# Two-layer block mixing RWKV, window attention, LRU and differential attention

A Trainium2 kernel in Tile, and a series of changes to it. Each change is traced through the code, then its result is given.

The kernel runs two layers over 640 tokens in five tiles of 128. Each layer multiplies the modulated input, kept as a high part self.hhi in HA and a low part self.hlo in HB, with weights that are loaded by DMA and split the same way, and three matmuls per chunk sum the products in PSUM. Four branches (RWKV at high priority, window attention, and the interleaved diff and lru generators) leave their results in self.mix; out_rest projects three of them into self.yo, out_rwkv adds the fourth, and post adds the residual and calls modulate, which writes self.hhi and self.hlo for the next layer. The large SBUF regions HA, HB, WP, WQ, ZA, K, KPP and F are tags with one slot each, and at() cuts views from the tile that new() entered last. Semaphores generated from each tile's access history order overlapping accesses, and a slot is released only after every access to its tile.

## The inputs

The reference program's inputs, by name, type and shape:

~~~text
x_prompt: float32 [1, 128, 1024]
x_sample: float32 [1, 512, 1024]
c: float32 [1, 1024]
cache_win_k: float32 [1, 2, 128, 2, 64]
cache_win_v: float32 [1, 2, 128, 2, 64]
cache_diff_k: float32 [1, 2, 128, 4, 2, 32]
cache_diff_v: float32 [1, 2, 128, 4, 64]
state_rwkv: float32 [1, 2, 2, 4, 64, 64]
state_lru: float32 [1, 2, 2, 256]
c_ctx: float32 [1024]
w_mod: float32 [2, 1024, 3072]
b_mod: float32 [2, 3072]
g_pre: float32 [2, 1024]
g_post: float32 [2, 1024]
w_in: float32 [2, 1024, 3456]
w_out: float32 [2, 1024, 1024]
rwkv_w0: float32 [2, 2, 256]
rwkv_w_up: float32 [2, 2, 64, 256]
rwkv_a0: float32 [2, 2, 256]
rwkv_a_up: float32 [2, 2, 64, 256]
rwkv_k_k: float32 [2, 256]
rwkv_k_a: float32 [2, 256]
rwkv_r_k: float32 [2, 4, 64]
rwkv_gn_g: float32 [2, 256]
rwkv_gn_b: float32 [2, 256]
win_sink: float32 [2, 4]
lru_conv_w: float32 [2, 4, 256]
lru_conv_b: float32 [2, 256]
lru_wa: float32 [2, 2, 4, 64, 64]
lru_ba: float32 [2, 2, 256]
lru_wx: float32 [2, 2, 4, 64, 64]
lru_bx: float32 [2, 2, 256]
lru_lambda: float32 [2, 2, 256]
diff_lambda: float32 [2, 4, 32]
diff_subln_g: float32 [2, 64]
~~~

## The kernel

This version passes the check below. Parts that the changes do not touch are left out, as marked.

~~~python
import itertools
import math
from contextlib import ExitStack, contextmanager
import numpy as np
import concourse.bass as bass
import concourse.tile as tile
from concourse import mybir
F32 = mybir.dt.float32
F32R = mybir.dt.float32r
I32 = mybir.dt.int32
AF = mybir.ActivationFunctionType
ALU = mybir.AluOpType
AX = mybir.AxisListType
PSUM = bass.MemoryType.PSUM
L = 2
D = 1024
T = 640
NT = 5
KC = 8
NCH = 10
EPS = 1e-6
C_ID = 0
C_AT = 128
C_WM = C_AT + 256
C_IND = C_WM + 256
C_SEL = C_IND + 2
C_C64 = C_SEL + 2
C_S64 = C_C64 + 256
C_C32 = C_S64 + 256
C_S32 = C_C32 + 128
C_EYE = C_S32 + 128
NCONST = C_EYE + 64
_o = 0
PCOL = {}
for _n, _w in [("gpre", 8), ("gpost", 8), ("bmod", 24), ("kk", 2), ("ka", 2), ("w0", 4), ("a0", 4), ("rk", 2),
               ("cw", 8), ("cb", 2), ("ba", 4), ("bx", 4), ("lam", 4), ("h0", 4), ("sub", 1),
               ("dl", 128), ("sink", 4)]:
    PCOL[_n] = _o
    _o += _w
NPAR = _o
DECAY = math.exp(-0.5)
U = 1280
SLOTS = {"HA": 4, "HB": 4, "WP": 3.2, "WQ": 3.2, "ZA": 4, "K": 4, "KPP": 0.2, "F": 14.2}
N_RAW = 2
RAW = 1024
f = lambda *us: tuple(("F", u) for u in us)
M_H = (("HA", 0), ("HB", 0))
M_WC = ((("WP", 0), ("WP", 1.6)), (("WQ", 0), ("WQ", 1.6)))
M_WF = ((("WP", 0), ("WP", 0.8)), (("WP", 1.6), ("WP", 2.4)))
M_SV, M_T1 = ("F", 0), f(13.2, 13.4, 13.6)
M_KF, M_RF, M_KK, M_WA = ("K", 0), ("K", 1), ("K", 2), ("K", 3)
M_TMO = 8
M_DQ = f(10, 11, 9)
M_ST = f(*(10 + 0.2 * k for k in range(10)))
M_LORA, M_SEG = ("F", 13.8), ("K", 3.5)
M_PT = (("ZA", 0), ("ZA", 0.5), ("ZA", 1), ("ZA", 1.5), ("ZA", 2), ("ZA", 2.5))
M_KR = (f(2, 3), f(4, 5))
M_AT = ("ZA", 0)
M_BKT = (f(4, 5), (("K", 0), ("K", 1)))
M_BK = (f(10, 11), f(6, 7))
M_KT = (("F", 6), ("K", 2))
M_X, M_IT, M_Z = (("F", 7), ("WQ", 2)), ((("KPP", 0), ("F", 7.8)), (("KPP", 0), ("WQ", 2.8))), (("F", 7), ("WQ", 2))
M_N = M_NT = f(12, 6)
M_NS, M_Y = (("WQ", 0), ("WQ", 2)), ("WQ", 1)
M_S, M_FIN = (("K", 2), ("K", 0)), ("K", 0.8)
M_SQ, M_GN, M_BON = ("WQ", 2), ("K", 2.4), ("WQ", 0)
M_MIX = (("K", 3), None, ("F", 12), ("F", 7))
M_EW = f(10, 10.4, 10.8, 11.2)
M_PK, M_CK, M_CKH, M_KPP = ("F", 13.2), ("WQ", 3), ("F", 13.95), ("KPP", 0)
M_QP, M_KP = (("ZA", 0), ("ZA", 2)), (("ZA", 1), ("ZA", 3))
M_E = (("K", 1), ("K", 1.5), ("F", 6), ("F", 6.5))
M_DSQ = ("F", 13.2)
M_CX, M_CV, M_LT, M_LH, M_LW = ("F", 2), ("F", 3.02), f(4.04, 4.54, 5.04) + (("K", 0),), ("K", 0.5), ("K", 2)
M_MS = ((("WQ", 0), ("WQ", 1)), (("HA", 0), ("HA", 1)), (("HA", 2), ("HA", 3)), (("HB", 0), ("HB", 1)))
M_WA_ = [("WP", 0), ("WP", 0.8), ("WP", 1.6), ("WP", 2.4), ("HB", 2), ("HB", 2.8)]
M_WB = [("ZA", 0), ("ZA", 0.8), ("ZA", 1.6), ("ZA", 2.4)]
M_YO = f(2, 2.8, 3.6, 4.4, 5.2)
M_GP = f(10, 11)
M_PX, M_HF = f(12, 12.8), f(8, 8.4, 9, 9.4)
M_X0, M_XN0, M_HF0, M_S80 = f(8, 8.8, 9.6, 10.4, 11.2), f(0, 0.8, 1.6, 2.4, 3.2), f(13, 13.4), f(12.8, 13.8)
M_MW0 = [("ZA", 0.8 * k) for k in range(5)] + [("K", 0.8 * k) for k in range(5)] + [("F", 4 + 0.8 * k) for k in range(5)]
del f
HP = 2000
E_BANKS = (6, 1), (2,), (7,)
CUT = 22
GATE = {0: (1, 0), 1: (1, 1), 2: (3, 0), 3: (3, 1), 6: (2, 0), 7: (2, 1), 13: (0, 0), 14: (0, 1)}
def _consts():
    c = np.zeros((128, NCONST), np.float32)
    c[:, C_ID:C_ID + 128] = np.eye(128, dtype=np.float32)
    s = (np.arange(128) % 64)[:, None]
    t = np.arange(64)[None]
    c[:, C_AT:C_AT + 256] = np.concatenate([s < t, s <= t, s > t, s >= t], 1)
    p = np.arange(128)
    c[:, C_WM:C_WM + 128] = np.where(p[None] >= p[:, None], 0.0, -1e30)
    c[:, C_WM + 128:C_WM + 256] = np.where(p[None] <= p[:, None], 0.0, -1e30)
    c[:, C_EYE:C_EYE + 64] = np.concatenate([np.eye(64), np.eye(64)], 0)
    c[:, C_IND] = p < 64
    c[:, C_IND + 1] = p >= 64
    for r in range(2):
        c[r::32, C_SEL + r] = 1.0
    tok = np.arange(512)
    pos = [(tok // 64).astype(np.float32), (tok % 64).astype(np.float32)]
    for dim, co, so in ((64, C_C64, C_S64), (32, C_C32, C_S32)):
        q = dim // 4
        inv = (np.float32(10000.0) ** (-np.arange(0, dim // 2, 2, dtype=np.float32) / np.float32(dim // 2))).astype(np.float32)
        cs, sn = [], []
        for ps in pos:
            ang = ps[:, None] * inv[None]
            cs += [np.cos(ang), np.cos(ang)]
            sn += [-np.sin(ang), np.sin(ang)]
        cs = np.concatenate(cs, 1).astype(np.float32)
        sn = np.concatenate(sn, 1).astype(np.float32)
        for i in range(4):
            c[:, co + i * dim:co + (i + 1) * dim] = cs[i * 128:(i + 1) * 128]
            c[:, so + i * dim:so + (i + 1) * dim] = sn[i * 128:(i + 1) * 128]
    return c
def _perm_gk(n0):
    i = np.arange(256).reshape(2, 2, 64)
    return n0 + i.transpose(1, 0, 2).reshape(-1)
TMC = 6
FMT = 15
def _col_order():
    r = np.arange
    ar, ak, av, wa, ag, bq, bk, bg, cx, cg, dq, dk, dv, dg = (
        0, 256, 512, 768, 896, 1152, 1408, 1664, 1920, 2176, 2432, 2688, 2944, 3200)
    tm = np.concatenate([r(bk, bk + 256), _perm_gk(bq), r(dk, dk + 256), r(dv, dv + 256), r(dq, dq + 256), r(av, av + 256)])
    fm = np.concatenate([_perm_gk(bg), r(dg, dg + 256), r(cx, cx + 256), r(cg, cg + 256),
                         r(ak, ak + 256), r(wa, wa + 128), r(ar, ar + 256), r(ag, ag + 256)])
    return tm, fm
def prepare(inp):
    f = lambda n: np.asarray(inp[n], np.float32)
    o = {}
    o["consts"] = _consts()
    o["x0"] = np.concatenate([f("x_sample")[0], f("x_prompt")[0]], 0)
    cc = np.stack([f("c")[0], f("c_ctx")], -1)
    o["cvec"] = np.ascontiguousarray(cc.reshape(KC, 128, 2).transpose(1, 0, 2))
    tm, fm = _col_order()
    w = f("w_in")
    def chunks(w, n):
        a = w.reshape(L, KC, 128, -1, n)
        return np.ascontiguousarray(a.transpose(0, 3, 2, 1, 4))
    o["w_tm"] = chunks(w[:, :, tm], 256)
    o["w_fm"] = chunks(w[:, :, fm], 128)
    rows = np.concatenate([np.arange(256), _perm_gk(256), np.arange(512, 1024)])
    o["w_o"] = chunks(f("w_out")[:, rows], 256)
    k = np.arange(D).reshape(KC, 1, 128)
    cols = np.concatenate([np.concatenate([k, D + k], 1).reshape(-1), 2 * D + np.arange(D)])
    o["w_m"] = chunks(f("w_mod")[:, :, cols], 256)
    par = np.zeros((L, 128, NPAR), np.float32)
    def put(n, a):
        par[:, :, PCOL[n]:PCOL[n] + a.shape[2]] = a
    fmv = lambda a: a.reshape(L, -1, 128).transpose(0, 2, 1)
    put("gpre", fmv(f("g_pre")))
    put("bmod", fmv(f("b_mod")))
    put("gpost", fmv(f("g_post")))
    put("kk", fmv(f("rwkv_k_k")))
    put("ka", fmv(f("rwkv_k_a")))
    put("w0", fmv(f("rwkv_w0").reshape(L, 512)))
    put("a0", fmv(f("rwkv_a0").reshape(L, 512)))
    put("rk", fmv(f("rwkv_r_k").reshape(L, 256)))
    put("cw", fmv(f("lru_conv_w").reshape(L, 1024)))
    put("cb", fmv(f("lru_conv_b")))
    put("ba", fmv(f("lru_ba").reshape(L, 512)))
    put("bx", fmv(f("lru_bx").reshape(L, 512)))
    put("lam", fmv(f("lru_lambda").reshape(L, 512)))
    put("h0", fmv(f("state_lru")[0].reshape(L, 512)))
    put("sub", np.tile(f("diff_subln_g"), (1, 2))[:, :, None])
    put("dl", np.broadcast_to(f("diff_lambda").reshape(L, 1, 128), (L, 128, 128)))
    sk = f("win_sink").reshape(L, 2, 2).transpose(0, 2, 1).reshape(L, 1, 4)
    put("sink", np.broadcast_to(sk, (L, 128, 4)))
    o["par"] = par
    o["rows"] = np.concatenate([f("rwkv_gn_g"), f("rwkv_gn_b")], 1)
    o["lora"] = np.ascontiguousarray(np.concatenate([f("rwkv_w_up"), f("rwkv_a_up")], 2).transpose(0, 2, 1, 3))
    lw = np.stack([f("lru_wa"), f("lru_wx")], 2)
    lw = lw.reshape(L, 2, 2, 2, 2, 64, 64).transpose(0, 4, 5, 1, 2, 3, 6)
    o["lruw"] = np.ascontiguousarray(lw.reshape(L, 128, 8, 64))
    st = f("state_rwkv")[0].reshape(L, 2, 2, 2, 64, 64)
    o["s0"] = np.ascontiguousarray(st.transpose(0, 3, 5, 1, 2, 4).reshape(L, 128, 4, 64))
    o["cwk"] = np.ascontiguousarray(f("cache_win_k")[0].reshape(L, 128, 128).transpose(0, 2, 1))
    o["cwv"] = np.ascontiguousarray(f("cache_win_v")[0].reshape(L, 128, 128))
    dk = f("cache_diff_k")[0].reshape(L, 128, 8, 32).transpose(0, 3, 2, 1)
    o["cdk"] = np.ascontiguousarray(np.concatenate([dk, dk, dk], 1))
    o["cdv"] = np.ascontiguousarray(f("cache_diff_v")[0].reshape(L, 128, 256))
    return o
OUTS = {"y": (T, D), "nwk": (L, 128, 128), "nwv": (L, 128, 128), "ndk": (L, 128, 256), "ndv": (L, 128, 256),
        "nsr": (L, 128, 4, 64), "nsl": (L, 128, 4)}
def finish(r):
    y = r["y"]
    sr = r["nsr"].reshape(L, 2, 64, 2, 2, 64).transpose(0, 3, 4, 1, 5, 2).reshape(1, L, 2, 4, 64, 64)
    sl = r["nsl"].reshape(L, 128, 2, 2).transpose(0, 2, 3, 1).reshape(1, L, 2, 256)
    c = np.ascontiguousarray
    return (c(y[512:])[None], c(y[:512])[None],
            r["nwk"].reshape(1, L, 128, 2, 64), r["nwv"].reshape(1, L, 128, 2, 64),
            r["ndk"].reshape(1, L, 128, 4, 2, 32), r["ndv"].reshape(1, L, 128, 4, 64), c(sr), c(sl))
class Net:
    def __init__(self, tc, es, I, O, dbg=None):
        self.tc, self.nc, self.I, self.O = tc, tc.nc, I, O
        self.dbg = dbg or {}
        nc = tc.nc
        self.V, self.A, self.G, self.P = nc.vector, nc.scalar, nc.gpsimd, nc.tensor
        self.pool = es.enter_context(tc.tile_pool(name="sb", bufs=1))
        self.ps = es.enter_context(tc.tile_pool(name="ps", bufs=1, space=PSUM))
        self.dram = es.enter_context(tc.tile_pool(name="dr", bufs=1, space=bass.MemoryType.DRAM))
        self.slots = {}
        self.banks = self.ps.tile([128, 8, 512], F32, name="banks")
        self.n = 0
        self.rot = {}
        self.sm_tag = "sm"
        self.t_banks = (4, 5)
    def sb(self, shape, tag, bufs=1, dt=F32):
        self.n += 1
        return self.pool.tile(list(shape), dt, tag=tag, bufs=bufs, name=f"{tag}_{self.n}")
    def new(self, *slots, dt=F32):
        for k in slots:
            self.n += 1
            self.slots[k] = dt, self.pool.tile([128, round(SLOTS[k] * U)], dt, tag=k, bufs=1, name=f"{k}_{self.n}")
    def at(self, place, shape, dt=F32):
        has, tile = self.slots[place[0]]
        o, n = round(place[1] * U), math.prod(shape[1:])
        assert o + n <= round(SLOTS[place[0]] * U), (place, shape)
        v = tile[0:shape[0], o:o + n]
        if dt != has:
            v = v.bitcast(dt)
        if len(shape) > 2:
            ax = "abcdef"[:len(shape) - 1]
            v = v.rearrange(f"p ({' '.join(ax)}) -> p {' '.join(ax)}", **dict(zip(ax, shape[1:])))
        return v
    def turn(self, key, places):
        k = self.rot.get(key, 0)
        self.rot[key] = k + 1
        return places[k % len(places)]
    def sm(self, shape, dt=F32):
        return self.sb(shape, self.sm_tag, 16 if self.sm_tag == "sm" else 12, dt)
    def psv(self, v, shape):
        v = v[0:shape[0], 0:math.prod(shape[1:])]
        if len(shape) > 2:
            ax = "abcdef"[:len(shape) - 1]
            v = v.rearrange(f"p ({' '.join(ax)}) -> p {' '.join(ax)}", **dict(zip(ax, shape[1:])))
        return v
    def bank(self, b, shape):
        return self.psv(self.banks[:, b, :], shape)
    def pair(self, b, shape=None):
        v = self.banks[:, b:b + 2, :]
        return v if shape is None else self.psv(v.rearrange("p a b -> p (a b)"), shape)
    def pg(self, shape):
        return self.bank(self.turn("g", (0, 1)), shape)
    def pt(self, shape):
        return self.bank(self.turn("t", self.t_banks), shape)
    def pr(self, shape):
        return self.bank(self.turn("r", self.r_banks), shape)
    def prp(self):
        return self.pair(self.turn("rp", self.r_pairs))
    def pp(self):
        return self.pair(self.turn("p", (4, 6)))
    def mm(self, out, lhsT, rhs, start=True, stop=True):
        self.P.matmul(out, lhsT, rhs, start=start, stop=stop)
    def dump(self, name, ap):
        if name in self.dbg:
            self.nc.sync.dma_start(self.dbg[name], ap)
    def rsqrt(self, out, x, scale, eps):
        V = self.V
# ... lines 262 to 277 left out
    def setup(self):
        nc, I = self.nc, self.I
        cv = self.sb([128, KC, 2], "cv")
        nc.sync.dma_start(cv, I["cvec"])
        self.c = self.sb([128, NCONST], "const")
        nc.sync.dma_start(self.c, I["consts"])
        self.ident = self.c[:, C_ID:C_ID + 128]
        self.cs = self.sb([128, KC, 32], "cs")
        self.G.memset(self.cs, 0.0)
        th = self.sb([128, KC, 2], "th")
        self.A.activation(th, cv, AF.Tanh, scale=0.5)
        h = self.sb([128, KC, 2], "th2")
        self.V.scalar_tensor_tensor(h, th, 1.0, cv, op0=ALU.add, op1=ALU.mult)
        self.V.tensor_scalar(self.cs[:, :, 0:2], h, 0.5, None, op0=ALU.mult)
        self.xd = self.dram.tile([T, D], F32, name="xd")
    def params(self, l):
        nc, I = self.nc, self.I
        p = self.sb([128, NPAR], "par", 2)
        nc.sync.dma_start(p, I["par"][l])
        return lambda n, j=0, w=1: p[:, PCOL[n] + j:PCOL[n] + j + w]
    def layer_weights(self, l):
        nc, I = self.nc, self.I
        self.lora = self.at(M_LORA, [128, 2, 256])
        nc.sync.dma_start(self.lora, I["lora"][l])
# ... lines 302 to 314 left out
    def mod_columns(self, s):
        ps = self.pg([128, 2, 2])
        for j in range(2):
            self.mm(ps[:, j, :], s[:, 128 * j:128 * j + 128], self.c[:, C_SEL:C_SEL + 2])
        return ps
    def modulation(self, l, par, start=False):
        V = self.V
        gmul, gadd = self.mod[l]
        for k in range(KC):
            self.mark("modulation")
            ps = self.mod_columns(self.mod_chunk(l, k, start))
            V.tensor_scalar(gadd[:, k, :], ps[:, 0, :], par("bmod", k), None, op0=ALU.add)
            t = self.sb([128, 2], "smm", 2)
            V.tensor_scalar(t, ps[:, 1, :], par("bmod", 8 + k), 1.0, op0=ALU.add, op1=ALU.add)
            V.tensor_scalar(gmul[:, k, :], t, par("gpre", k), None, op0=ALU.mult)
            yield
    def gates(self, l, par):
        gg = self.gg
        for i in range(4):
            self.mark("modulation")
            ps = self.mod_columns(self.mod_chunk(l, KC + i, False))
            for j in range(2):
                k = 2 * i + j
                self.V.tensor_scalar(gg[:, k, :], ps[:, j, :], par("bmod", 16 + k), par("gpost", k), op0=ALU.add, op1=ALU.mult)
            yield
    def mod_tiles(self, l):
        self.mod[l] = self.sb([128, KC, 2], "gmul", 2), self.sb([128, KC, 2], "gadd", 2)
    def gate_rows(self):
        self.gp = [self.at(u, [128, 1024]) for u in M_GP]
        for st in range(2):
            for q in range(2):
                ps = self.pg([128, 512])
                for k in range(4):
                    self.mm(ps[:, 128 * k:128 * k + 128], self.gg[:, 4 * q + k, st:st + 1].to_broadcast([128, 128]), self.ident)
                self.A.activation(self.gp[st][:, 512 * q:512 * q + 512], ps, AF.Copy)
    def norm(self, x, xn):
        ss = self.sm([128, 1])
        self.A.activation(xn, x, AF.Square, accum_out=ss)
        r = self.sm([128, 1])
        self.rsqrt(r, ss, 1.0 / D, EPS)
        self.V.tensor_scalar(xn, x, r, None, op0=ALU.mult)
    def modulate(self, i, xn, mod, places):
# ... lines 357 to 359 left out
        for q in range(2):
# ... lines 361 to 364 left out
            for k in range(4):
                kk = 4 * q + k
                self.A.activation(h[:, k, :], ps[:, k, :], AF.Identity,
                                  bias=gadd[:, kk, st:st + 1], scale=gmul[:, kk, st:st + 1])
            self.split(self.hhi[:, 4 * q:4 * q + 4, tk], self.hlo[:, 4 * q:4 * q + 4, tk], h)
    def split(self, hi, lo, x, eng=None):
        if eng == "act":
            self.A.activation(hi, x, AF.Copy)
        else:
            self.G.tensor_scalar(hi, x, 1.0, 0.0, op0=ALU.mult, op1=ALU.add)
        self.V.tensor_tensor(lo, x, hi.bitcast(F32), op=ALU.subtract)
    def raw(self):
        self.n += 1
        return self.pool.tile([128, RAW], F32, tag="raw", bufs=N_RAW, name=f"raw_{self.n}")
    def weight(self, pieces, hi, lo):
        for src, sel in pieces:
            k, n = src.shape[1:]
            w = self.raw()[:, 0:k * n].rearrange("p (k n) -> p k n", n=n)
            self.nc.sync.dma_start(w, src)
            self.split(sel(hi), sel(lo), w, "act")
        return hi, lo
    def w256(self, src):
        places = self.turn("wc", M_WC)
        if self.slots["WQ"][0] != F32R:
            places = M_WC[0]
        if isinstance(src, list):
            n = 128 * len(src)
            pieces = [(a, lambda t, j=j: t[:, :, 128 * j:128 * j + 128]) for j, a in enumerate(src)]
        else:
            n = 256
            pieces = [(src[:, 4 * j:4 * j + 4, :], lambda t, j=j: t[:, 4 * j:4 * j + 4, :]) for j in range(2)]
        return self.weight(pieces, *(self.at(u, [128, KC, n], F32R) for u in places))
    def w128(self, src):
        return self.weight([(src, lambda t: t)], *(self.at(u, [128, KC, 128], F32R) for u in self.turn("wf", M_WF)))
    def gemm_tm(self, ps, ahi, alo, w):
        hi, lo = w
        n = len(ahi)
        for k in range(n):
            self.mm(ps, ahi[k], hi[k], start=k == 0, stop=False)
            self.mm(ps, ahi[k], lo[k], start=False, stop=False)
            self.mm(ps, alo[k], hi[k], start=False, stop=k == n - 1)
    def gemm_fm(self, ps, w, j, half):
        hi, lo = w
        s = slice(320 * half, 320 * half + 320)
        c = slice(128 * j, 128 * j + 128)
        for k in range(KC):
            self.mm(ps, hi[:, k, c], self.hhi[:, k, s], start=k == 0, stop=False)
            self.mm(ps, hi[:, k, c], self.hlo[:, k, s], start=False, stop=False)
            self.mm(ps, lo[:, k, c], self.hhi[:, k, s], start=False, stop=k == KC - 1)
    def t1(self, shape):
        return self.at(self.turn("t1", M_T1), shape)
    def rope(self, E, dst, x, i, nh, dim, co, so):
        c = self.c
        cs = c[:, co + i * dim:co + (i + 1) * dim].unsqueeze(1).to_broadcast([128, nh, dim])
        sn = c[:, so + i * dim:so + (i + 1) * dim].rearrange("p (g t s) -> p g t s", g=2, t=2)
        t1 = dst.rearrange("p (h d) -> p h d", d=dim)
        t2 = self.t1([128, 2, nh, 2, dim // 4])
        E.tensor_tensor(t1, x.rearrange("p (h d) -> p h d", d=dim), cs, op=ALU.mult)
        xs = x.rearrange("p (h g t s) -> p t h g s", g=2, t=2, s=dim // 4)
        ds = dst.rearrange("p (h g t s) -> p t h g s", g=2, t=2, s=dim // 4)
        for t in range(2):
            E.tensor_tensor(t2[:, t], xs[:, 1 - t], sn[:, :, t, :].unsqueeze(1).to_broadcast([128, nh, 2, dim // 4]), op=ALU.mult)
            E.tensor_tensor(ds[:, t], ds[:, t], t2[:, t], op=ALU.add)
    def tm_alloc(self, l):
# ... lines 429 to 434 left out
        self.qkv = self.dram.tile([3, 128, NT, 256], F32, tag="qkv", bufs=2, name=f"qkv_{self.n}")
# ... lines 436 to 440 left out
    def tm_chunk(self, l, ch):
        w = [[t[:, k, :] for k in range(KC)] for t in self.w256(self.I["w_tm"][l, ch])]
        later = None
        for i in (4, 0, 1, 2, 3):
            self.mark("tm_chunk")
            tk = slice(i * 128, i * 128 + 128)
            ps = self.pg([128, 256])
            self.gemm_tm(ps, [self.hhi[:, k, tk] for k in range(KC)], [self.hlo[:, k, tk] for k in range(KC)], w)
            if later:
                later()
# ... lines 451 to 465 left out
            def rest():
                pt = self.pt([128, 128])
                self.P.transpose(pt, r, self.ident)
                A.activation(self.kT[:, i * 128:i * 128 + 128], pt, AF.Copy)
# ... lines 470 to 476 left out
            def rest():
                pt = self.pt([128, 2, 128])
                for g in range(2):
                    self.P.transpose(pt[:, g, :], r[:, 128 * g:128 * g + 128], self.ident)
                A.activation(self.qT[:, :, tk], pt, AF.Copy)
# ... lines 482 to 503 left out
    def fm(self, l, ts, w):
        for j, t in enumerate(ts):
            for half in range(2):
                ps = self.pg([128, 320])
                self.gemm_fm(ps, w, j, half)
                self.fm_evac(l, t, half, ps)
    def fm_evac(self, l, t, half, ps):
        A, V = self.A, self.V
# ... lines 512 to 526 left out
        elif t in (4, 5):
            if t == 4 and half == 0:
                self.cx = self.at(M_CX, [128, 2, 646])
                self.G.memset(self.cx, 0.0)
            m = t - 4
# ... lines 532 to 549 left out
    def window_probs(self, i, g):
        V, A = self.V, self.A
# ... lines 552 to 581 left out
    def window_values(self, i, g, n, lo, hi, e, s, es):
        V, A, P = self.V, self.A, self.P
# ... lines 584 to 618 left out
    def diff_lam(self, l, lam_init):
        V, A = self.V, self.A
        pr = self.at(M_CKH, [128, 2, 32])
        dl = self.par("dl", 0, 128).rearrange("p (a b c) -> p a b c", a=2, b=2)
        V.tensor_tensor(pr, dl[:, :, 0, :], dl[:, :, 1, :], op=ALU.mult)
        sm = self.sm([128, 2])
        V.reduce_sum(sm, pr, axis=AX.X)
        A.activation(sm, sm, AF.Exp)
        d = self.sm([128, 1])
        V.tensor_tensor(d, sm[:, 0:1], sm[:, 1:2], op=ALU.subtract)
        self.nlam = self.sb([128, 1], "nlam")
        V.tensor_scalar(self.nlam, d, -1.0, -lam_init, op0=ALU.mult, op1=ALU.add)
    def diff_pack(self, l, h):
        A, V, G, P = self.A, self.V, self.G, self.P
# ... lines 633 to 663 left out
    def diff_probs(self, h, i, qp, kp, kpp):
        V, A = self.V, self.A
# ... lines 666 to 669 left out
        sums = self.sm([128, 2])
        e = [self.at(self.turn("e", M_E), [128, 2, 320]) for m in range(2)]
        for m in range(2):
            ps = self.pair(4 + 2 * m)
# ... lines 674 to 680 left out
    def diff_values(self, h, i, e, sums):
        V, A, P = self.V, self.A, self.P
# ... lines 683 to 704 left out
    def diff(self, l, lam_init):
        V, G, P = self.V, self.G, self.P
        self.mark("diff")
        self.diff_lam(l, lam_init)
        self.dqt, self.dkt, self.dv = (self.at(u, [128, NT, 256]) for u in M_DQ)
        for j, t in enumerate((self.dqt, self.dkt, self.dv)):
            self.nc.sync.dma_start(t, self.qkv[j])
        self.dr0 = self.sb([128, 2, 2 * NT], "dr0")
        self.dvc = self.sb([128, 256], "ctx")
        self.nc.sync.dma_start(self.dvc, self.I["cdv"][l])
        self.dy = self.dqt
        last = None
        packs = self.diff_pack(l, 0)
        for h in range(4):
            for i in (4, 0, 1, 2, 3):
                self.mark("diff")
                u = self.diff_probs(h, i, *packs)
                if last:
                    self.diff_values(*last)
                last = u
                if h == 2 and i == 0:
                    self.diff_out(0, lam_init)
                if i == 2 and h < 3:
                    nxt = self.diff_pack(l, h + 1)
                yield
            packs = nxt
        self.mark("diff")
        self.diff_values(*last)
        self.diff_out(1, lam_init)
    def diff_out(self, m, lam_init):
        V, G, P = self.V, self.G, self.P
# ... lines 736 to 753 left out
    def lru(self, l):
        V, A, G = self.V, self.A, self.G
        self.mark("lru")
        cx = self.cx
        lruw = self.at(M_LW, [128, 8, 64])
        self.nc.sync.dma_start(lruw, self.I["lruw"][l])
        y = self.at(M_CV, [128, 2, 646])
        for m in range(2):
            V.tensor_scalar(y[:, m, 2:645], cx[:, m, 2:645], self.par("cw", 4 + m), self.par("cb", m),
# ... lines 763 to 788 left out
        for m in range(2):
            h0 = self.at(M_LH, [128, T])
            for d in range(2):
                j = 2 * d + m
                t0_, t1_, a, q = (self.at(u, [128, T]) for u in M_LT)
                th = [t0_, t1_]
                for gate in range(2):
# ... lines 796 to 831 left out
    def rwkv_norm(self):
        V, A, G, P = self.V, self.A, self.G, self.P
# ... lines 834 to 867 left out
    def rwkv_pre(self, d):
        V, A, G = self.V, self.A, self.G
# ... lines 870 to 880 left out
        for m in range(2):
# ... lines 882 to 902 left out
            KR = self.KR[d, m] = self.at(M_KR[d][m], [128, NCH, 2, 64])
# ... lines 904 to 910 left out
            BK = self.bk[d, m] = self.at(M_BK[d][m], [128, NT, 4, 64])
# ... lines 912 to 920 left out
    def rwkv_mats(self, d):
        V = self.V
        AT = self.AT[d] = self.at(M_AT, [128, 2, NT, 4, 128])
# ... lines 924 to 935 left out
    def rwkv_ends(self, d):
        A, G, P = self.A, self.G, self.P
# ... lines 938 to 948 left out
    def rwkv_keys(self, d):
        A, P, AT, SV = self.A, self.P, self.AT[d], self.SV
        KT = self.KT = self.at(M_KT[d], [128, NT, 4, 64])
# ... lines 952 to 970 left out
    def rwkv_inv(self, d):
        V, A, G, nc = self.V, self.A, self.G, self.nc
        AT = self.AT[d]
        self.n += 1
        xd, nd, ntd = (self.dram.tile([80, 32, 32], F32, tag=f"inv{k}", bufs=2, name=f"inv{k}_{self.n}") for k in range(3))
# ... lines 976 to 980 left out
        X, N = self.at(M_X[d], [80, 32, 32]), self.at(M_N[d], [80, 32, 32])
# ... lines 982 to 984 left out
        for j in (range(31, 0, -1) if d == 0 else range(31)):
# ... lines 986 to 989 left out
            for cs, e in parts:
                n = cs.stop - cs.start
                if n > 0:
                    E = (G, V)[e]
# ... lines 994 to 1000 left out
        NT_ = self.at(M_NT[d], [128, 20, 32])
# ... lines 1002 to 1028 left out
    def step(self, d, c):
        return c if d == 0 else (7 - c if c < 8 else 17 - c)
    def rwkv_solve(self, d):
        V, A, G, P = self.V, self.A, self.G, self.P
        AT, KT, SV = self.AT[d], self.KT, self.SV
        NS = self.NS[d] = self.at(M_NS[d], [128, NCH, 2, 64])
# ... lines 1035 to 1038 left out
        for i0 in range(0, NT, 2):
# ... lines 1040 to 1062 left out
            for m in range(2):
                KR = self.KR[d, m][:, 2 * i0:2 * i0 + 2 * n].rearrange("q (i p) a t -> q p i a t", p=2)
# ... lines 1065 to 1086 left out
    def rwkv_chain(self, l):
        V, A, G, nc = self.V, self.A, self.G, self.nc
        S = self.S = [self.at(u, [128, 8, 2, 64]) for u in M_S]
        s0 = self.I["s0"][l].rearrange("p (d m) i -> p d m i", d=2)
        fin = self.at(M_FIN, [128, 2, 2, 64])
        for d in range(2):
            nc.sync.dma_start(S[d][:, 0], s0[:, d])
# ... lines 1094 to 1113 left out
    def rwkv_read(self, l):
        V = self.V
# ... lines 1116 to 1133 left out
    def rwkv_out(self, l):
        V, A, G, P, nc = self.V, self.A, self.G, self.P, self.nc
        gn = self.at(M_GN, [128, 512])
        nc.sync.dma_start(gn, self.I["rows"][l, 0:512].partition_broadcast(128))
        gb = lambda o: gn[:, o:o + 256].unsqueeze(1).to_broadcast([128, NT, 256])
        bon = self.at(M_BON, [128, NT, 4, 64])
        for p in range(2):
            rw = slice(64 * p, 64 * p + 64)
            G.tensor_tensor(bon[rw], self.SV[rw, :, p], self.bon[rw].rearrange("p (i h) -> p i h", h=4).unsqueeze(3)
                            .to_broadcast([64, NT, 4, 64]), op=ALU.mult)
        bon = bon.rearrange("p i h e -> p i (h e)")
        G.tensor_tensor(bon, bon, gb(256), op=ALU.add)
        y = self.Y
        yv = y.rearrange("p i (h d) -> p (i h) d", d=64)
        bc = lambda z: z.unsqueeze(2).to_broadcast([128, 20, 64])
        mu = self.sm([128, 20])
        V.reduce_sum(mu, yv, axis=AX.X)
        V.tensor_scalar(mu, mu, 1.0 / 64, None, op0=ALU.mult)
        V.tensor_tensor(yv, yv, bc(mu), op=ALU.subtract)
        sq = self.at(M_SQ, [128, 20, 64])
        A.activation(sq, yv, AF.Square)
        ss = self.sm([128, 20])
        V.reduce_sum(ss, sq, axis=AX.X)
        rs = self.sm([128, 20])
        self.rsqrt(rs, ss, 1.0 / 64, 64e-5)
        V.tensor_tensor(yv, yv, bc(rs), op=ALU.mult)
        V.tensor_tensor(y, y, gb(0), op=ALU.mult)
        V.tensor_tensor(y, y, bon, op=ALU.add)
        for i in range(NT):
            pt = self.pr([128, 2, 128])
            for m in range(2):
                P.transpose(pt[:, m, :], y[:, i, 128 * m:128 * m + 128], self.ident)
            mx = self.mix[0][:, :, i * 128:(i + 1) * 128]
            V.scalar_tensor_tensor(mx, pt, 0.5, mx, op0=ALU.mult, op1=ALU.mult)
    def split_mix(self, b):
        hi, lo = (self.at(u, [128, 2, T], F32R) for u in M_MS[b])
        self.split(hi, lo, self.mix[b])
        return [hi[:, 0], hi[:, 1]], [lo[:, 0], lo[:, 1]]
    def w_out(self, l, n, b, place):
        hi, lo = (self.at((place[0], place[1] + u), [128, 2, 256], F32R) for u in (0, 0.4))
        return self.weight([(self.I["w_o"][l, n][:, 2 * b:2 * b + 2, :], lambda t: t)], hi, lo)
    def out_rest(self, l):
        mh, ml = [], []
        for b in (1, 2, 3):
            h, o = self.split_mix(b)
            mh, ml = mh + h, ml + o
        self.yo = [self.at(u, [128, 1024]) for u in M_YO]
        for n in range(4):
            w = [self.w_out(l, n, b, self.turn("wa", M_WA_)) for b in (1, 2, 3)]
            w = [[t[:, j] for q in w for t in (q[part],) for j in range(2)] for part in range(2)]
            for i in (4, 0, 1, 2, 3):
                tk = slice(i * 128, i * 128 + 128)
                ps = self.pg([128, 256])
                self.gemm_tm(ps, [a[:, tk] for a in mh], [a[:, tk] for a in ml], w)
                self.A.activation(self.yo[i][:, 256 * n:256 * n + 256], ps, AF.Copy)
    def out_rwkv(self, l, mod):
        w = [self.w_out(l, n, 0, M_WB[n]) for n in range(4)]
        w = [[[t[:, j] for j in range(2)] for t in q] for q in w]
        mh, ml = self.split_mix(0)
        for i in (4, 0, 1, 2, 3):
            tk = slice(i * 128, i * 128 + 128)
            ps = self.pair(self.turn("o", (0, 2)), [128, 4, 256])
            for n in range(4):
                self.gemm_tm(ps[:, n, :], [a[:, tk] for a in mh], [a[:, tk] for a in ml], w[n])
            y = self.yo[i]
            self.V.tensor_tensor(y, y, ps.rearrange("p a b -> p (a b)"), op=ALU.add)
            self.post(l, i, y, mod)
    def post(self, l, i, y, mod):
        V, A, nc = self.V, self.A, self.nc
        x = self.at(self.turn("px", M_PX), [128, 1024])
        nc.sync.dma_start(x, (self.I["x0"] if l == 0 else self.xd)[i * 128:(i + 1) * 128, :])
        ss = self.sm([128, 1])
        A.activation(self.pair(4, [128, 1024]), y, AF.Square, accum_out=ss)
        r = self.sm([128, 1])
        self.rsqrt(r, ss, 1.0 / D, EPS)
        V.scalar_tensor_tensor(y, y, r, self.gp[0 if i < 4 else 1], op0=ALU.mult, op1=ALU.mult)
        self.G.tensor_tensor(x, x, y, op=ALU.add)
        nc.sync.dma_start((self.xd if l + 1 < L else self.O["y"])[i * 128:(i + 1) * 128, :], x)
        if l + 1 < L:
            self.norm(x, y)
            self.modulate(i, y, mod, M_HF)
    def mark(self, label):
        pass
    def run(self):
        self._l = 0
        self.mark("setup")
        self.setup()
        par = self.params(0)
        self.new("F", "ZA", "K")
        xn = []
        for i in (4, 0, 1, 2, 3):
            x = self.at(M_X0[i], [128, 1024])
            self.nc.sync.dma_start(x, self.I["x0"][i * 128:(i + 1) * 128, :])
            xn.append((i, self.at(M_XN0[i], [128, 1024])))
            self.mark("prenorm")
            self.norm(x, xn[-1][1])
        self.mark("modulation")
        self.t_banks = (4, 5, 6, 7)
        self.mod = {}
        self.mod_tiles(0)
        for _ in self.modulation(0, par, True):
            pass
        self.mark("prenorm")
        self.new("HA", "HB", "WP", "WQ", dt=F32R)
        self.hhi, self.hlo = (self.at(u, [128, KC, T], F32R) for u in M_H)
        for i, z in xn:
            self.modulate(i, z, self.mod[0], M_HF0)
        for l in range(L):
            par = self.layer(l, par)
    def layer(self, l, par):
        lam_init = 0.8 - 0.6 * math.exp(-0.3 * l)
        I = self.I
        self._l = l
        self.par = par
        self.mix = {}
        self.rot = {}
        self.t_banks = (4, 5)
        self.r_banks, self.r_pairs = (2, 3, 6, 7), (2, 6)
        if l:
            self.new("ZA")
        self.new("KPP")
        self.layer_weights(l)
        self.tm_alloc(l)
        self.gg = self.sb([128, KC, 2], "gg")
        mods = [self.gates(l, par)]
        nxt = None
        if l + 1 < L:
            nxt = self.params(l + 1)
            self.mod_tiles(l + 1)
            mods.append(self.modulation(l + 1, nxt))
        mods = itertools.chain(*mods)
        self.mark("fm1")
        for ts in ((8, 9), (10, 11), (12,)):
            self.fm(l, ts, self.w256([I["w_fm"][l, t] for t in ts]))
        self.tm_chunk(l, 5)
        with self.first():
            self.mark("rwkv_norm")
            self.rwkv_norm()
            for name in ("pre", "mats", "ends", "inv", "keys"):
                self.stage(name, 0)
        self.sm_tag = "sm"
        for ch in (1, 0, 3, 4, 2):
            self.tm_chunk(l, ch)
            next(mods, None)
            next(mods, None)
        self.new("WQ")
        with self.first():
            self.stage("solve", 0)
        self.r_banks, self.r_pairs, self.t_banks = E_BANKS
        with self.first():
            for name in ("pre", "mats", "ends", "inv", "keys", "solve"):
                self.stage(name, 1)
        self.sm_tag = "smw"
        win = self.window(l)
        for t in (13, 14, 2, 3, 6, 7):
            for _ in range(2):
                next(win, None)
            self.mark("fm2")
            self.fm(l, (t,), self.w128(I["w_fm"][l, t]))
        for _ in win:
            pass
        for t in (0, 1):
            self.mark("fm2")
            self.fm(l, (t,), self.w128(I["w_fm"][l, t]))
        self.r_banks, self.r_pairs = (2, 3), (2,)
        with self.first():
            self.mark("rwkv_chain")
            self.rwkv_chain(l)
            self.mark("rwkv_read")
            self.rwkv_read(l)
            self.mark("rwkv_out")
            self.rwkv_out(l)
        for t in (4, 5):
            self.mark("fm2")
            self.fm(l, (t,), self.w128(I["w_fm"][l, t]))
        self.t_banks = (0, 1)
        self.sm_tag = "sm"
        self.new("ZA", "KPP", dt=F32R)
        lru = self.lru(l)
        for n, _ in enumerate(self.diff(l, lam_init)):
            if n % 4 == 3:
                next(lru, None)
        for _ in itertools.chain(lru, mods):
            pass
        self.t_banks = (4, 5, 6, 7)
        self.mark("out_rest")
        self.out_rest(l)
        self.mark("gate_rows")
        self.gate_rows()
        self.mark("out_rwkv")
        self.new("WQ", dt=F32R)
        self.t_banks = (6, 7)
        self.out_rwkv(l, self.mod.get(l + 1))
        return nxt
    @contextmanager
    def first(self):
        tag, self.sm_tag = self.sm_tag, "smr"
        with self.tc.high_priority(offset=HP):
            yield
        self.sm_tag = tag
    def stage(self, name, d):
        self.mark(f"rwkv_{name}{d}_")
        getattr(self, "rwkv_" + name)(d)
def body(tc, I, O, dbg=None):
    with ExitStack() as es:
        Net(tc, es, I, O, dbg).run()
def context(nc):
    return tile.TileContext(nc, schedule_with_timeline_sim=True)
def kernel(**inputs):
    import concourse.bacc as bacc
    from concourse.bass_utils import run_bass_kernel_spmd
    nc = bacc.Bacc("TRN2", target_bir_lowering=False, num_devices=1)
    arrays = prepare(inputs)
    I = {n: nc.dram_tensor(f"in_{n}", a.shape, F32, kind="ExternalInput").ap() for n, a in arrays.items()}
    O = {n: nc.dram_tensor(f"out_{n}", s, F32, kind="ExternalOutput").ap() for n, s in OUTS.items()}
    with context(nc) as tc:
        body(tc, I, O)
    r = run_bass_kernel_spmd(nc, [{f"in_{n}": a for n, a in arrays.items()}], core_ids=[0])
    return finish({n: r.results[0][f"out_{n}"] for n in OUTS})
~~~

## The check

Each version is built for the chip and then run in the instruction-level simulator with its race detector on. The run must end, and the outputs must be finite and agree with the reference within bounds. A version can fail by a data race (a PSUM bank conflict among them), a semaphore race, a deadlock, NaN or inf, wrong values, a read of memory that it has not written, or a refusal by the build. The simulator fills memory that was never written with NaN and refuses most reads of bytes that still belong to an earlier tile. Tile gives a tile its slot at its first write; tiles of one tag take their slots in the order in which the code first writes them, while other ready work may be reordered; a deadlock over slots is found when the kernel is built.

## Change 1, to the kernel above

~~~diff
--- before.py
+++ after.py
@@ -62,15 +62,15 @@
 M_X, M_IT, M_Z = (("F", 7), ("WQ", 2)), ((("KPP", 0), ("F", 7.8)), (("KPP", 0), ("WQ", 2.8))), (("F", 7), ("WQ", 2))
 M_N = M_NT = f(12, 6)
 M_NS, M_Y = (("WQ", 0), ("WQ", 2)), ("WQ", 1)
-M_S, M_FIN = (("K", 2), ("K", 0)), ("K", 0.8)
-M_SQ, M_GN, M_BON = ("WQ", 2), ("K", 2.4), ("WQ", 0)
+M_S, M_FIN = (("K", 2.1), ("K", 0)), ("K", 0.8)
+M_SQ, M_GN, M_BON = ("WQ", 2), ("K", 2.5), ("WQ", 0)
 M_MIX = (("K", 3), None, ("F", 12), ("F", 7))
 M_EW = f(10, 10.4, 10.8, 11.2)
 M_PK, M_CK, M_CKH, M_KPP = ("F", 13.2), ("WQ", 3), ("F", 13.95), ("KPP", 0)
 M_QP, M_KP = (("ZA", 0), ("ZA", 2)), (("ZA", 1), ("ZA", 3))
-M_E = (("K", 1), ("K", 1.5), ("F", 6), ("F", 6.5))
+M_E = tuple(("HA", 0.5 * k) for k in range(8))
 M_DSQ = ("F", 13.2)
-M_CX, M_CV, M_LT, M_LH, M_LW = ("F", 2), ("F", 3.02), f(4.04, 4.54, 5.04) + (("K", 0),), ("K", 0.5), ("K", 2)
+M_CX, M_CV, M_LT, M_LH, M_LW = ("K", 1), ("HB", 0), tuple(("HB", 1.02 + 0.5 * k) for k in range(4)), ("HB", 3.1), ("K", 2.1)
 M_MS = ((("WQ", 0), ("WQ", 1)), (("HA", 0), ("HA", 1)), (("HA", 2), ("HA", 3)), (("HB", 0), ("HB", 1)))
 M_WA_ = [("WP", 0), ("WP", 0.8), ("WP", 1.6), ("WP", 2.4), ("HB", 2), ("HB", 2.8)]
 M_WB = [("ZA", 0), ("ZA", 0.8), ("ZA", 1.6), ("ZA", 2.4)]
@@ -1309,12 +1309,14 @@
         self.t_banks = (0, 1)
         self.sm_tag = "sm"
         self.new("ZA", "KPP", dt=F32R)
+        self.new("HA", "HB")
         lru = self.lru(l)
         for n, _ in enumerate(self.diff(l, lam_init)):
             if n % 4 == 3:
                 next(lru, None)
         for _ in itertools.chain(lru, mods):
             pass
+        self.new("HA", "HB", dt=F32R)
         self.t_banks = (4, 5, 6, 7)
         self.mark("out_rest")
         self.out_rest(l)
~~~

The change moves the places of S[0], gn, M_E, cx and the lru scratch, mostly into HA and HB, and allocates HA and HB as F32 before diff and lru and as F32R after them. Two things are to be checked: whether the self.hhi and self.hlo that modulate writes belong to the HA and HB tiles then current, and whether cx at ("K", 1) overlaps nothing live in K.

`run` builds `self.hhi, self.hlo` once, over the HA and HB tiles it allocates; `new` only replaces the entry in `self.slots`, so the two views stay on run's tiles. Each tag has `bufs=1`. In layer 0 `post` calls `self.modulate(i, y, mod, M_HF)`, whose `self.split` writes both views, so run's tiles keep their slots until then. That `y` is `self.yo[i]`, filled in `out_rest` from matmuls over what `split_mix` writes into the F32R pair. The F32R pair comes after the F32 pair of the same tags. The F32 HB is first written by lru's `V.tensor_scalar(y[:, m, 2:645], ...`, the F32 HA through `M_E` in `diff_probs`, and both need the slots that run's tiles hold. One slot per tag, and its holder waits on the work that asks for it.

cx has 2 x 646 = 1292 floats, K elements 1280 to 2572. `fin` ends at 1280, S[0] and lruw begin at 2688, mix[0] at 3840, so K is sound. The build stops at the first F32 writes into HA and HB.

Verdict: it deadlocks.

Result: the version deadlocked.

~~~text
DeadlockException: Deadlock detected!
Tile hb_659_10444 (needed by I-10445, InstTensorScalarPtr from kernel.py::786) is waiting for a slot of tag 'hb' of pool 'sb' (bufs=1); all of that tag's slots are held by hb_264_4642.
Tile sp4_658_10442 (needed by I-10443, InstTensorScalarPtr from kernel.py::784) is waiting for a slot of tag 'sp4' of pool 'sb' (bufs=1); all of that tag's slots are held by sp4_263_4640.
Tile WQ_390_5889 (needed by I-5906, InstTensorScalarPtr from kernel.py::374) is waiting for a slot of tag 'WQ' of pool 'sb' (bufs=1); all of that tag's slots are held by WQ_150_2309.
Tile ctx_498_6362 (needed by I-6363, InstDMACopy from kernel.py::439) is waiting for a slot of tag 'ctx' of pool 'sb' (bufs=1); all of that tag's slots are held by ctx_238_4427.
[cut]
~~~

## Change 2, to the kernel above

~~~diff
--- before.py
+++ after.py
@@ -62,15 +62,15 @@
 M_X, M_IT, M_Z = (("F", 7), ("WQ", 2)), ((("KPP", 0), ("F", 7.8)), (("KPP", 0), ("WQ", 2.8))), (("F", 7), ("WQ", 2))
 M_N = M_NT = f(12, 6)
 M_NS, M_Y = (("WQ", 0), ("WQ", 2)), ("WQ", 1)
-M_S, M_FIN = (("K", 2), ("K", 0)), ("K", 0.8)
-M_SQ, M_GN, M_BON = ("WQ", 2), ("K", 2.4), ("WQ", 0)
+M_S, M_FIN = (("K", 2.1), ("K", 0)), ("K", 0.8)
+M_SQ, M_GN, M_BON = ("WQ", 2), ("K", 2.5), ("WQ", 0)
 M_MIX = (("K", 3), None, ("F", 12), ("F", 7))
 M_EW = f(10, 10.4, 10.8, 11.2)
 M_PK, M_CK, M_CKH, M_KPP = ("F", 13.2), ("WQ", 3), ("F", 13.95), ("KPP", 0)
 M_QP, M_KP = (("ZA", 0), ("ZA", 2)), (("ZA", 1), ("ZA", 3))
-M_E = (("K", 1), ("K", 1.5), ("F", 6), ("F", 6.5))
+M_E = tuple(("HA", 0.5 * k) for k in range(8))
 M_DSQ = ("F", 13.2)
-M_CX, M_CV, M_LT, M_LH, M_LW = ("F", 2), ("F", 3.02), f(4.04, 4.54, 5.04) + (("K", 0),), ("K", 0.5), ("K", 2)
+M_CX, M_CV, M_LT, M_LH, M_LW = ("K", 1), ("HB", 0), tuple(("HB", 1.02 + 0.5 * k) for k in range(4)), ("HB", 3.1), ("K", 2.1)
 M_MS = ((("WQ", 0), ("WQ", 1)), (("HA", 0), ("HA", 1)), (("HA", 2), ("HA", 3)), (("HB", 0), ("HB", 1)))
 M_WA_ = [("WP", 0), ("WP", 0.8), ("WP", 1.6), ("WP", 2.4), ("HB", 2), ("HB", 2.8)]
 M_WB = [("ZA", 0), ("ZA", 0.8), ("ZA", 1.6), ("ZA", 2.4)]
@@ -1309,6 +1309,7 @@
         self.t_banks = (0, 1)
         self.sm_tag = "sm"
         self.new("ZA", "KPP", dt=F32R)
+        self.new("HA", "HB")
         lru = self.lru(l)
         for n, _ in enumerate(self.diff(l, lam_init)):
             if n % 4 == 3:
~~~

The change moves the places of S[0], gn, M_E, cx and the lru scratch, mostly into HA and HB, and allocates HA and HB as F32 before diff and lru. Two things are to be checked: whether the F32R views that split_mix and w_out take of F32 tiles are valid matmul operands, and whether self.hhi and self.hlo belong to current tiles when modulate writes them.

`at` returns `v.bitcast(dt)` when the tile's dtype differs from the one asked for. F32 and F32R are both four bytes wide, so no offset moves. `split` writes hi and lo through the same F32R views that `gemm_tm` hands to `mm`. This place sets no order between tiles and does not decide.

`self.hhi` and `self.hlo` are made once in `run`, over its HA and HB, and `new` leaves them there. In layer 0 lru's `V.tensor_scalar(y[:, m, 2:645], ...` is the first write of the F32 HB and wants the single HB slot. Run's HB holds it until all its accesses are done, and these include the `self.split` in `modulate`. `post` calls that with `y = self.yo[i]`, and `out_rest` fills `self.yo` from matmuls over `split_mix(3)` at ("HB", 0) and ("HB", 1), in the F32 HB. That tile has no slot, so the circle closes. HA closes likewise, through `M_E` and `split_mix(1)`; the build deadlocks.

Verdict: it deadlocks.

Result: the version deadlocked.

~~~text
DeadlockException: Deadlock detected!
Tile hb_657_10442 (needed by I-10443, InstTensorScalarPtr from kernel.py::786) is waiting for a slot of tag 'hb' of pool 'sb' (bufs=1); all of that tag's slots are held by hb_264_4642.
Tile sp4_656_10440 (needed by I-10441, InstTensorScalarPtr from kernel.py::784) is waiting for a slot of tag 'sp4' of pool 'sb' (bufs=1); all of that tag's slots are held by sp4_263_4640.
Tile WQ_388_5887 (needed by I-5904, InstTensorScalarPtr from kernel.py::374) is waiting for a slot of tag 'WQ' of pool 'sb' (bufs=1); all of that tag's slots are held by WQ_150_2309.
Tile ctx_496_6360 (needed by I-6361, InstDMACopy from kernel.py::439) is waiting for a slot of tag 'ctx' of pool 'sb' (bufs=1); all of that tag's slots are held by ctx_238_4427.
[cut]
~~~

## Change 3, to the kernel above

~~~diff
--- before.py
+++ after.py
@@ -1315,6 +1315,7 @@
                 next(lru, None)
         for _ in itertools.chain(lru, mods):
             pass
+        self.new("HA", "HB", dt=F32R)
         self.t_banks = (4, 5, 6, 7)
         self.mark("out_rest")
         self.out_rest(l)
~~~

The change allocates HA and HB anew as F32R after diff and lru, just before out_rest. Two things are to be checked: whether every part of the new HA and HB that out_rest reads is first written by split_mix or w_out, and whether the self.hhi and self.hlo that post writes through modulate belong to tiles that still hold their slots.

`split_mix(1)` and `split_mix(2)` each write two views of 1280 floats, at HA 0, 1, 2 and 3; `split_mix(3)` writes HB 0 and 1. `w_out` writes 512 floats each for hi and lo, so its places ("HB", 2) and ("HB", 2.8) cover HB 2 to 3.6. The matmuls of `out_rest` read these same views, each after its `split`. Nothing unwritten is read.

`self.hhi` and `self.hlo` still view the tiles that `run` allocated, since `new` changes only `self.slots`. In layer 0 the first write of the new HA is `self.G.tensor_scalar(hi, x, ...` for `split_mix(1)`, and of the new HB the same line for `split_mix(3)`. Each tag has one slot, held by run's tile until all its accesses are done. These include the `self.split` in `modulate`, reached from `post` with `y = self.yo[i]`. `self.yo` comes from matmuls that read the new HA and HB. So the new tiles wait for the old ones, the old ones wait for `modulate`, and `modulate` waits for the new tiles: the build deadlocks.

Verdict: it deadlocks.

Result: the version deadlocked.

~~~text
DeadlockException: Deadlock detected!
Tile HA_374_5431 (needed by I-5433, InstTensorScalarPtr from kernel.py::374) is waiting for a slot of tag 'HA' of pool 'sb' (bufs=1); all of that tag's slots are held by HA_70_329.
Tile WQ_543_8109 (needed by I-10259, InstDMACopy from kernel.py::658) is waiting for a slot of tag 'WQ' of pool 'sb' (bufs=1); all of that tag's slots are held by WQ_388_5887.
Tile ctx_629_10225 (needed by I-10226, InstDMACopy from kernel.py::714) is waiting for a slot of tag 'ctx' of pool 'sb' (bufs=1); all of that tag's slots are held by ctx_496_6360.
Tile HB_375_5432 (needed by I-5437, InstTensorScalarPtr from kernel.py::374) is waiting for a slot of tag 'HB' of pool 'sb' (bufs=1); all of that tag's slots are held by HB_71_330.
[cut]
~~~

## Change 4, to the kernel above

~~~diff
--- before.py
+++ after.py
@@ -1309,6 +1309,7 @@
         self.t_banks = (0, 1)
         self.sm_tag = "sm"
         self.new("ZA", "KPP", dt=F32R)
+        self.new("HA", "HB")
         lru = self.lru(l)
         for n, _ in enumerate(self.diff(l, lam_init)):
             if n % 4 == 3:
~~~

The change allocates HA and HB anew as F32 before diff and lru and leaves every place unchanged. Two things are to be checked: whether the self.hhi and self.hlo that modulate writes in out_rwkv belong to tiles that still hold their slots, and whether the F32R views that split_mix and w_out take of the F32 HA and HB are valid matmul operands.

`self.hhi, self.hlo` are assigned once in `run`, as views of the HA and HB allocated there. The added `self.new("HA", "HB")` replaces only the entries in `self.slots`. With the places unchanged, the F32 HA is first written in layer 0 by `split_mix(1)` at ("HA", 0), and the F32 HB by `split_mix(3)` at ("HB", 0). Each tag has one slot, and run's tile keeps it until every access is done, including the `self.split` in `modulate` that writes `self.hhi` and `self.hlo`. `post` calls `modulate` with `y = self.yo[i]`, and `out_rest` computes `self.yo` from matmuls over the `split_mix` views. Split waits for the slot, the slot for `modulate`, `modulate` for `self.yo`, and `self.yo` for split.

`at` bitcasts these tiles to F32R at equal width, and `split` writes through the views that `mm` reads, so the dtype adds no order and does not decide. The circle over one HA slot and one HB slot deadlocks the build.

Verdict: it deadlocks.

Result: the version deadlocked.

~~~text
DeadlockException: Deadlock detected!
Tile HA_232_4413 (needed by I-5433, InstTensorScalarPtr from kernel.py::374) is waiting for a slot of tag 'HA' of pool 'sb' (bufs=1); all of that tag's slots are held by HA_70_329.
Tile WQ_543_8109 (needed by I-10261, InstDMACopy from kernel.py::658) is waiting for a slot of tag 'WQ' of pool 'sb' (bufs=1); all of that tag's slots are held by WQ_388_5887.
Tile ctx_631_10227 (needed by I-10228, InstDMACopy from kernel.py::714) is waiting for a slot of tag 'ctx' of pool 'sb' (bufs=1); all of that tag's slots are held by ctx_496_6360.
Tile HB_233_4414 (needed by I-5437, InstTensorScalarPtr from kernel.py::374) is waiting for a slot of tag 'HB' of pool 'sb' (bufs=1); all of that tag's slots are held by HB_71_330.
[cut]
~~~

## Change 5, to the kernel above

~~~diff
--- before.py
+++ after.py
@@ -1309,12 +1309,14 @@
         self.t_banks = (0, 1)
         self.sm_tag = "sm"
         self.new("ZA", "KPP", dt=F32R)
+        self.new("HA", "HB")
         lru = self.lru(l)
         for n, _ in enumerate(self.diff(l, lam_init)):
             if n % 4 == 3:
                 next(lru, None)
         for _ in itertools.chain(lru, mods):
             pass
+        self.new("HA", "HB", dt=F32R)
         self.t_banks = (4, 5, 6, 7)
         self.mark("out_rest")
         self.out_rest(l)
~~~

The change allocates HA and HB as F32 before diff and lru and again as F32R before out_rest, with every place unchanged. Two things are to be checked: whether F32 tiles that nothing writes between the two calls leave the slots of HA and HB free, and whether the self.hhi and self.hlo that modulate later writes belong to tiles that still hold their slots.

The place tables that name HA or HB are `M_H`, `M_MS` and `M_WA_`. `M_H` is used in `run`; `M_MS` and `M_WA_` serve `split_mix` and `w_out`, which `out_rest` calls after the second `new`. The F32 pair is therefore never written, and a tile takes its slot at its first write, so that pair holds nothing. It also releases nothing: the single slot of each tag stays with the tile that `run` allocated.

`self.hhi` and `self.hlo` are views of run's tiles, since `new` changes only `self.slots`. In layer 0 `split_mix(1)` is the first write of the F32R HA and `split_mix(3)` reaches the F32R HB; both need those slots. Run's tiles give them up only after the `self.split` in `modulate`, which `post` calls with `y = self.yo[i]`. `out_rest` fills `self.yo` from matmuls that read the `split_mix` views. The F32R pair waits for run's pair, which waits for `modulate`, which waits for matmuls on the F32R pair, so the build deadlocks.

Verdict: it deadlocks.

Result: the version deadlocked.

~~~text
DeadlockException: Deadlock detected!
Tile HA_376_5433 (needed by I-5435, InstTensorScalarPtr from kernel.py::374) is waiting for a slot of tag 'HA' of pool 'sb' (bufs=1); all of that tag's slots are held by HA_70_329.
Tile WQ_545_8111 (needed by I-10263, InstDMACopy from kernel.py::658) is waiting for a slot of tag 'WQ' of pool 'sb' (bufs=1); all of that tag's slots are held by WQ_390_5889.
Tile ctx_633_10229 (needed by I-10230, InstDMACopy from kernel.py::714) is waiting for a slot of tag 'ctx' of pool 'sb' (bufs=1); all of that tag's slots are held by ctx_498_6362.
Tile HB_377_5434 (needed by I-5439, InstTensorScalarPtr from kernel.py::374) is waiting for a slot of tag 'HB' of pool 'sb' (bufs=1); all of that tag's slots are held by HB_71_330.
[cut]
~~~
